# A change to a kernel

A Trainium2 kernel in raw Bass. Each change is traced through the code before it is run; then its result is given, and at the end why.

## The inputs

From the reference program:

~~~python
D_MODEL = 1024
BATCH = 1
SEQ = 256
DEPTH = 2
CTX_LEN = 256
GRID_W = 64
N_BRANCH = 3
BRANCH_W = D_MODEL // 2
RET_HEADS = 4
RET_DK = BRANCH_W // RET_HEADS
DIFF_HEADS = 4
DIFF_DV = BRANCH_W // DIFF_HEADS
DIFF_DQK = DIFF_DV // 2
MLP_GROUPS = 4
MLP_GW = BRANCH_W // MLP_GROUPS
CHUNK = 128
RET_CHUNK = 128
Q_BLOCK = 128
ROPE_BASE = 10000.0
EPS = 1e-6
KV_SIZES = (BRANCH_W, BRANCH_W, BRANCH_W, BRANCH_W)
REST_SIZES = (BRANCH_W,) * 7 + (N_BRANCH * D_MODEL,)
IN_SIZES = KV_SIZES + REST_SIZES
KV_COLS = 4 * BRANCH_W
IN_COLS = KV_COLS + 7 * BRANCH_W + N_BRANCH * D_MODEL
HEAD_DIM = 64
SB_HEADS = 8
FOX_HEADS = 8
DSA_HEADS = 8
DSA_KV_HEADS = 2
DSA_GROUP = DSA_HEADS // DSA_KV_HEADS
IDX_HEADS = 4
IDX_DIM = 64
BRANCH_WIDTH = SB_HEADS * HEAD_DIM
D_FF = 4 * D_MODEL
ROPE_THETA = 500000.0
ROT_DIM = HEAD_DIM // 4
TOPK_MAX = 256
NORM_EPS = 1e-6
COL_TOTAL = sum(COL_SIZES)
COL_SPLITS = tuple(sum(COL_SIZES[:i + 1]) for i in range(len(COL_SIZES) - 1))
def setup_inputs(seed=0):
    out = dict(first_inputs(seed))
    for name, value in second_inputs(seed + 1).items():
        if name != "x":
            out[name + "_2"] = value
    return out
def setup_inputs(seed=0):
    import zlib
    import numpy as np
    out = dict(_drawn_inputs(seed))
    spreads = {}
    factors = {'diff_lambda_k': 4.013, 'g_mix_2': 2.68, 'g_final_2': 2.712}
    for name, (base, spread) in spreads.items():
        noise = np.random.default_rng([zlib.crc32(name.encode()), seed]).standard_normal(out[name].shape)
        drawn = base * np.exp(spread * noise) if base else spread * noise
        out[name] = jnp.asarray(drawn.astype(out[name].dtype))
    for name, factor in factors.items():
        out[name] = (out[name] * factor).astype(out[name].dtype)
    return out
~~~

## The kernel

This version passes the check below. Parts that the changes do not touch are left out, as marked.

~~~python
import math
from contextlib import ExitStack, contextmanager
import numpy as np
import concourse.bass as bass
from concourse import mybir
F32, F32R, BF16, I32 = mybir.dt.float32, mybir.dt.float32r, mybir.dt.bfloat16, mybir.dt.int32
ACT, ALU, AX = mybir.ActivationFunctionType, mybir.AluOpType, mybir.AxisListType
P = 128
D = 1024
S = 256
TT = S // P
KT = D // P
CH = 512
SLAB_K = 2
MODZ, MODW, MODN = 8, 3, 256
SLOTS = 4
DEPTH = 2
W = 512
# ... lines 19 to 27 left out
PART = 32
PAIRS = H2 // 2
IN1 = 11 * W + 3 * D
QA, KA, VA, QB, KB, VB, FL, QC, KC, VC, QI, KI, WI, GL = np.cumsum(
    [0, W, W, W, W, W, W, NF, W, 128, 128, 256, 64, NI]).tolist()
IN2 = GL + 3 * D
RK, RV, DKc, DV, RQ, RG, DQ, DG, MU, MV, MG = (i * W for i in range(11))
# ... lines 35 to 37 left out
    def __call__(self, sem, n=1):
# ... lines 39 to 53 left out
def constants():
    p = np.arange(P)
    tok = np.arange(S, dtype=np.float32)
    rows, cols = (np.arange(S) // 64).astype(np.float32), (np.arange(S) % 64).astype(np.float32)
# ... lines 58 to 61 left out
        both = np.stack([np.cos(ang), np.sin(ang)], axis=1).astype(np.float32)
# ... lines 63 to 73 left out
    parts = dict(
        ident=np.eye(P, dtype=np.float32), pick=pick.reshape(P, -1), rope_r=angles(DK1), rope_d=angles(DH), reach=reach,
# ... lines 76 to 100 left out
def build(nc, g, out):
# ... lines 102 to 111 left out
    with ExitStack() as ctx:
        def sem(name):
            return ctx.enter_context(nc.semaphore(name))
# ... lines 115 to 132 left out
        tT = sb("tT", [P, 4, H1, S])
# ... lines 134 to 139 left out
        h_pairs = [[buf[:, 2 * q:2 * q + 2] for q in range(KT // 2)] for buf in (hhi, hlo)]
# ... lines 141 to 151 left out
        normed = sb_at("normed", [P, TT, D], F32, place["o"] + D * 4)
        cb = place["at"]
        state = sb("state", [P, H1, 2, DK1])
        cdkT = sb("cdkT", [P, H1, S])
# ... lines 156 to 173 left out
        modT = sb("modT", [P, 2, KT, 2])
# ... lines 175 to 179 left out
        ident, later, every, upto = cst["ident"], cst["later"], cst["every"], cst["upto"]
# ... lines 181 to 232 left out
        g_banks = ctx.enter_context(nc.psum_tensor("G", [P, 4, CH], F32))
        a_banks = ctx.enter_context(nc.psum_tensor("A", [P, 4, CH], F32))
        G = [g_banks[:, i] for i in range(4)]
        A = [a_banks[:, i] for i in range(4)]
# ... lines 237 to 240 left out
        HB_FIRST = [A[0], A[3], A[3], A[3]]
# ... lines 242 to 268 left out
        projected, evacuated, out_projected, out_evacuated = (sem(n) for n in (
            "projected", "evacuated", "out_projected", "out_evacuated"))
# ... lines 271 to 273 left out
        rms_ready, norm_ready, h_turned, h_high, h_split = (sem(n) for n in (
            "rms_ready", "norm_ready", "h_turned", "h_high", "h_split"))
# ... lines 276 to 280 left out
        roped, turned, turned_copied = sem("roped"), sem("turned"), sem("turned_copied")
        state_v, state_sum, state_copied = sem("state_v"), sem("state_sum"), sem("state_copied")
        ret_scores, ret_weights, ret_cross, cross_read, ret_out, ret_read = (sem(n) for n in (
            "ret_scores", "ret_weights", "ret_cross", "cross_read", "ret_out", "ret_read"))
        diff_scores, diff_max, diff_exp, diff_mixed, diff_aT, diff_out, diff_read = (sem(n) for n in (
            "diff_scores", "diff_max", "diff_exp", "diff_mixed", "diff_aT", "diff_out", "diff_read"))
# ... lines 287 to 293 stand in the diff
        branch_out, merged = sem("branch_out"), sem("merged")
        idx_dots, idx_relu, idx_summed = (sem(n) for n in ("idx_dots", "idx_relu", "idx_summed"))
        forget_in, forget_exp, forget_log, forget_ready, cum_out, cum_copied = (sem(n) for n in (
# ... lines 297 to 309 left out
        N_FIRST = sizes["ident"] + sizes["pick"]
# ... lines 311 to 323 left out
        GATE_HOMES = [RK, RQ, DKc, DQ, RV, DV]
# ... lines 325 to 332 left out
        def _(sp):
            w = Tally(sp)
            def slab(mat, row, col, slot, n=CH):
                sp.wait_ge(lo_ready, w(lo_ready))
                src = mat[bass.ds(row, SLAB_K * P), bass.ds(col, n)].rearrange("(k p) n -> p k n", p=P)
                sp.dma_start(raw[:, slot, :, 0:n], src).then_inc(raw_full[slot], 16)
# ... lines 339 to 345 left out
            def mod_slab():
# ... lines 347 to 350 left out
                if i < 4 * SLOTS:
                    h, part = divmod(q, 2)
                    src = flat["w_mod"][part * D // 2:(part + 1) * D // 2, h * D + c * MODN:h * D + (c + 1) * MODN]
                    if i >= MODZ:
                        sp.wait_ge(mod_used, w(mod_used))
                    sp.dma_start(modz[:, i % MODZ], src.rearrange("(k p) n -> p k n", p=P)).then_inc(modz_full[i % MODZ], 16)
                else:
                    src = flat["w_mod"][l * D + q * SLAB_K * P:l * D + (q + 1) * SLAB_K * P, c * CH:(c + 1) * CH]
                    src = src.rearrange("(k p) n -> p k n", p=P)
                    if i >= 4 * SLOTS + MODW:
                        sp.wait_ge(modw_used, w(modw_used))
                    sp.dma_start(modw[:, i % MODW], src).then_inc(modw_full[i % MODW], 16)
# ... lines 363 to 446 left out
        def _(act):
            w = Tally(act)
            def link(ins):
                ins.then_inc(act_step, 1)
                act.wait_ge(act_step, w(act_step))
            def split(slot, n=CH):
                act.wait_ge(raw_full[slot], w(raw_full[slot], 16))
                act.activation(whi[:, slot, :, 0:n], raw[:, slot, :, 0:n], ACT.Copy).then_inc(hi_ready, 1)
# ... lines 455 to 460 left out
            def evacuate(p, dst, func, scale=None, n=CH, beside=None):
                split_chunk_but_last(n, beside)
                for t in range(TT):
                    act.wait_ge(projected, w(projected))
                    act.activation(dst[t], G[2 * p + t][:, 0:dst[t].shape[-1]], func, scale=1.0 if scale is None else scale[t])\
                       .then_inc(evacuated, 1)
                split(SLOTS - 1, n)
                if beside is not None:
                    beside(SLOTS - 1)
# ... lines 470 to 486 left out
            def columns(dst, c):
                return [dst[:, t, bass.ds(c, CH)] for t in range(TT)]
# ... lines 489 to 493 left out
            def turned_high(scale, shift, banks=HB, quarters=range(4), high=h_pairs[0]):
                for q in quarters:
                    act.wait_ge(h_turned, w(h_turned))
# ... lines 497 to 502 left out
                    ins.then_inc(h_high, 1)
# ... lines 504 to 507 left out
            def copy_turned(dsts, scales):
                for n, (dst, scale) in enumerate(zip(dsts, scales)):
                    act.wait_ge(turned, w(turned))
                    act.activation(dst, A[n % 4][:, 0:dst.shape[-1]], ACT.Copy, scale=scale).then_inc(turned_copied, 1)
            def split_high(dsts, bank=0):
                for n, dst in enumerate(dsts, bank):
                    act.wait_ge(split_turned, w(split_turned))
                    act.activation(dst, A[n % 4][:], ACT.Copy).then_inc(split_hi, 1)
# ... lines 516 to 531 left out
            def square_sum(src, t, n):
                part = ss[:, 2 * n + t:2 * n + t + 1]
                act.activation(junk[:, n * CH:(n + 1) * CH], src, ACT.Square, accum_out=part).then_inc(squared, 1)
# ... lines 535 to 553 left out
            def merge(more, in_first, final=False, beside=None, first=0, edge=None):
# ... lines 555 to 582 left out
                for n in range(D // CH):
                    act.wait_ge(weights_used, w(weights_used))
                    split(2 * n)
                    for t in range(TT):
                        act.wait_ge(projected, w(projected))
                        act.activation(oproj[:, t, n * CH:(n + 1) * CH], G[2 * n + t][:], ACT.Copy).then_inc(out_evacuated, 1)
# ... lines 589 to 602 left out
            def mod_copy():
                act.wait_ge(mod_used, w(mod_used, SLOTS))
                act.activation(modrow[:], A[2][:, 0:MODN], ACT.Copy).then_inc(mod_copied, 1)
            def first_chunks():
                def next_split(n):
                    act.wait_ge(weights_used, w(weights_used))
                    split(n % SLOTS)
# ... lines 610 to 622 left out
                for n in (4, 5, 6):
                    next_split(n)
                mod_copy()
# ... lines 626 to 634 stand in the diff
                for c, col in enumerate((RK, RQ, DKc)):
                    for t in range(TT):
                        act.wait_ge(projected, w(projected))
                        act.activation(z[:, t, col:col + W], (G[0:2], G[2:4], A[0:2])[c][t][:], ACT.Copy).then_inc(evacuated, 1)
                    split((13 + c) % SLOTS)
            for n, (is_x, l, full) in enumerate(PASSES):
# ... lines 641 to 658 left out
                elif n == 2:
                    evacuate(0, columns(z, RK), ACT.Copy)
# ... lines 661 to 666 left out
                heads_dst = [((cdkT[:] if a == 2 and not is_x else tT[:, a])[:, 2 * b:2 * b + 2], DH ** -0.5 if a == 3 else 1.0)
                             for a in range(4) for b in range(2)]
                def copy_heads(g):
                    act.wait_ge(turned, w(turned))
                    dst, scale = heads_dst[g]
                    act.activation(dst.rearrange("p h s -> p (h s)"), A[g % 2][:], ACT.Copy, scale=scale).then_inc(turned_copied, 1)
                def beside_rv(s):
                    copy_heads(s)
                def beside_dv(s):
# ... lines 676 to 685 stand in the diff
                        decays((s + 2,), l)
                    elif s == SLOTS - 2:
# ... lines 688 to 693 left out
                elif n == 2:
                    evacuate(1, columns(z, RV), ACT.Copy)
                if n == 0:
                    act.wait_ge(evacuated, 2 * TT + 3 * TT)
# ... lines 698 to 704 left out
                def copy_states():
                    for b, bank in enumerate(STATE_BANKS[n]):
                        act.wait_ge(state_sum, w(state_sum))
                        act.activation(state[:, 2 * b:2 * b + 2].rearrange("p h d n -> p (h d n)"), bank[:], ACT.Copy,
# ... lines 709 to 711 left out
                elif n == 2:
                    evacuate(0, columns(z, DKc), ACT.Copy)
# ... lines 714 to 721 left out
                else:
                    evacuate(1, columns(z, DQ) if full else ctx_values, ACT.Copy, beside=beside_dq if full else beside_ctx_dv)
                if n == 0:
# ... lines 725 to 731 stand in the diff
                late_dst = [columns(z, c) for c in LATE + GATE_HOMES]
                if n == 0:
# ... lines 734 to 743 left out
                for h in range(H1):
# ... lines 745 to 756 left out
                    for t in range(TT):
                        act.wait_ge(diff_out, w(diff_out))
                        act.activation(o[:, 2, t, h * P:(h + 1) * P], G[t][:, 0:P], ACT.Copy).then_inc(diff_read, 1)
# ... lines 760 to 763 left out
                def silu(c):
                    act.activation(z[:, :, c:c + W], z[:, :, c:c + W], ACT.Silu).then_inc(gates_ready, 1)
                def sigmoid(c):
                    home = z[:, :, GATE_HOMES[c]:GATE_HOMES[c] + W]
                    act.activation(home, home, ACT.Sigmoid).then_inc(gates_ready, 1)
# ... lines 769 to 790 left out
                def beside_merge(u):
# ... lines 792 to 797 left out
                    if u == 2 and n < 2:
                        act.wait_ge(stream_scale, w(stream_scale))
                        for t in range(TT):
                            act.activation(normed[:, t], (cx if is_x else x)[:, t], ACT.Copy, scale=rstd[:, t:t + 1]).then_inc(norm_ready, 1)
# ... lines 802 to 824 left out
            def layer(l):
# ... lines 826 to 828 left out
                if l == 0:
                    for q in range(4):
                        act.wait_ge(h_turned, w(h_turned))
# ... lines 832 to 834 left out
                        ins.then_inc(h_high, 1)
# ... lines 836 to 856 left out
                def copy_weights(j):
                    act.wait_ge(sm_turned, w(sm_turned))
                    act.activation(tmp[:, j % 2, 1], PAIR[j % 2][:, :, 0:3 * P], ACT.Copy).then_inc(sm_copied, 1)
# ... lines 860 to 867 left out
                def outputs_high(j):
                    grp, q = divmod(j // 2, 2)
                    act.wait_ge(heads_out, w(heads_out))
                    act.activation(two_kt(ohi[:, grp], 4)[q], OUT[q][:], ACT.Copy).then_inc(split_hi, 1)
# ... lines 872 to 926 left out
                def squared_high(j):
                    for n in range(2):
                        act.wait_ge(ff_sq, w(ff_sq))
                        act.activation(squares_hi[j % 2][:, 2 * n:2 * n + 2], squares_of(j, n), ACT.Copy).then_inc(split_hi, 1)
                def step(j):
# ... lines 932 to 939 left out
                    else:
                        for n, pair in enumerate(UP_PAIRS):
                            act.wait_ge(up_done, w(up_done))
                            act.activation(frelu[:, n].rearrange("p (b s) -> p b s", b=2), pair[:, :, S:2 * S], ACT.Copy)                               .then_inc(up_copied, 1)
# ... lines 944 to 963 left out
                for t in range(TT):
# ... lines 965 to 972 left out
                    act.activation(x[:, t, 0:CH], frelu[:, t], ACT.Copy, scale=rstd[:, t:t + 1]).then_inc(out_scaled, 1)
# ... lines 974 to 978 left out
        def _(dve):
            w = Tally(dve)
            def link(ins):
                ins.then_inc(dve_step, 1)
                dve.wait_ge(dve_step, w(dve_step))
            def norm(src):
                dve.wait_ge(rms_ready, w(rms_ready))
                link(dve.reciprocal(rstd[:, 0:TT], rms[:, 0:TT]))
                for t in range(TT):
                    dve.tensor_scalar(normed[:, t], src[:, t], rstd[:, t:t + 1], None, ALU.mult).then_inc(norm_ready, 1)
            def stream_low(n, quarters):
                a = 0 if PASSES[n][0] else 1
                turned_low(lambda k: modT[:, 1, k, a:a + 1], lambda k: modT[:, 0, k, a:a + 1], HB_FIRST if n == 0 else HB_EDGE,
                           quarters, h_ctx_pairs if n == 2 else h_pairs)
            def turned_low(scale, shift, banks=HB, quarters=range(4), pairs=h_pairs):
                for q in quarters:
                    high, low = pairs[0][q], pairs[1][q]
                    dve.wait_ge(h_high, w(h_high))
                    parts = [(k, banks[q][:, (k % 2) * S:(k % 2 + 1) * S]) for k in range(2 * q, 2 * q + 2)]
                    if shift is not None:
# ... lines 999 to 1002 left out
                        ins = dve.tensor_tensor(low, both, high.bitcast(F32), ALU.subtract)
                    else:
                        for k, part in parts:
# ... lines 1006 to 1011 stand in the diff
            mods = {"n": 0}
            def mod_accs(c):
                return [(a, A[2 + a], modacc[:, a]) for a in range(2)] if c < 6 else [(0, A[c - 4], modacc[:, c - 6])]
            def mod_slab():
                i = mods["n"]
                mods["n"] += 1
                c, q = divmod(i, SLOTS)
# ... lines 1019 to 1033 left out
            def mod_slabs(count):
                for _ in range(count):
                    mod_slab()
# ... lines 1037 to 1051 left out
            def first_shift_scale(q):
                ks = slice(2 * q, 2 * q + 2)
                rows = A[2][:, MODN:MODN + 4 * KT].rearrange("p (c k a) -> p c k a", c=2, a=2)[:, :, ks]
# ... lines 1055 to 1068 left out
            def first_tile(l, b):
                dve.wait_ge(tile_turned, w(tile_turned))
                for q in range(2 * b, 2 * b + 2):
# ... lines 1072 to 1077 left out
                    ins.then_inc(h_split, 1)
            def second_tile_low(l):
                for q in range(4):
                    dve.wait_ge(h_high, w(h_high))
# ... lines 1082 to 1084 left out
                    ins.then_inc(h_split, 1)
# ... lines 1086 to 1104 left out
            def residual(src, splits):
                dve.wait_ge(gate_in, w(gate_in, 16))
                dve.wait_ge(h_split, splits)
# ... lines 1108 to 1120 left out
            def split_low(dst_hi, dst_lo, banks=A):
                for n, (hi, lo) in enumerate(zip(dst_hi, dst_lo)):
                    dve.wait_ge(split_hi, w(split_hi))
                    dve.tensor_tensor(lo, banks[n % len(banks)][:], hi.bitcast(F32), ALU.subtract).then_inc(split_lo, 1)
# ... lines 1125 to 1134 left out
            def turn_merged(part, n):
                dve.wait_ge(merged, w(merged, 3 * TT))
                home = a_banks[:, 2 * n:2 * n + 2].rearrange("p a (b t s) -> p (a b) t s", b=2, t=TT)
                for i in range(P // PART):
                    for j in range(P // PART):
                        rows, feats = slice(i * PART, (i + 1) * PART), slice(j * PART, (j + 1) * PART)
# ... lines 1141 to 1174 left out
            def decay_rates():
# ... lines 1176 to 1188 left out
                dve.tensor_tensor(lg[:].rearrange("p l d h -> p (l d h)"), t1, acc, ALU.subtract).then_inc(lg_ready, 1)
# ... lines 1190 to 1195 left out
            def lambdas():
                dve.wait_ge(lam_exp, w(lam_exp))
                for l in range(DEPTH):
                    start = 0.8 - 0.6 * math.exp(-0.3 * l)
                    link(dve.tensor_tensor(nlam[:, l:l + 1], lam[:, 2 * l + 1:2 * l + 2], lam[:, 2 * l:2 * l + 1], ALU.subtract))
                    link(dve.tensor_scalar(nlam[:, l:l + 1], nlam[:, l:l + 1], -start, None, ALU.add))
            def angles():
# ... lines 1203 to 1209 left out
                link(dve.tensor_scalar(ang[:, 3], ang[:, 3], big, None, ALU.subtract))
                turn = [6.28125, 0.00193500518798828125, 2 * math.pi - 6.28125 - 0.00193500518798828125]
                src = ang[:, 1]
                for c in turn:
                    link(dve.scalar_tensor_tensor(ang[:, 2], ang[:, 3], -c, src, ALU.mult, ALU.add))
                    src = ang[:, 2]
# ... lines 1216 to 1220 left out
            dve.wait_ge(params_in, w(params_in, 16))
            for n, (is_x, l, full) in enumerate(PASSES):
# ... lines 1223 to 1230 stand in the diff
                            dve.wait_ge(dve_step, w(dve_step))
                def decays(heads, l):
# ... lines 1233 to 1237 left out
                if n > 0:
                    stream_low(n, (None, (2, 3), (2, 3), (3,))[n])
                if n == 0:
                    dve.wait_ge(h_split, SLOTS)
                    mod_slabs(4)
# ... lines 1243 to 1246 left out
                def state_values():
                    dve.wait_ge(reach_ready, w(reach_ready))
                    for h in range(H1):
                        for t in range(TT):
                            dst = e[:, h % 2, t, h // 2 * 2 * DK1:]
                            for d in range(2):
                                ins = dve.tensor_scalar(dst[:, d * DK1:(d + 1) * DK1],
                                                        z[:, t, RV + h * DK1:RV + (h + 1) * DK1],
                                                        reachv[:, 2 * t, d, h:h + 1], None, ALU.mult)
                        ins.then_inc(state_v, 1)
                def state_values_from_bank():
                    homes = z[:, :, RQ:RQ + 4 * W].rearrange("p b (a n) -> p b a n", a=2)
                    dve.wait_ge(reach_ready, w(reach_ready))
                    for t in range(TT):
                        values = G[2 + t][:].rearrange("p (b a n) -> p b a n", b=2, a=2)
                        for d in range(2):
                            at = (t * 2 + d) * DK1
# ... lines 1264 to 1278 stand in the diff
                    decays((0, 1), l)
                    sum_rows(0)
                    decays((2, 3), l)
                    other_constants()
                    mod_slabs(4)
# ... lines 1284 to 1286 left out
                dve.wait_ge(evacuated, w(evacuated, 2 * TT if n < 3 else 0))
                if is_x:
                    for c, (col, heads, table) in enumerate(((RK, H1, rope_r), (RQ, H1, rope_r), (DKc, 2 * H1, rope_d),
                                                             (DQ, 2 * H1, rope_d))):
                        v = z[:, :, col:col + W].rearrange("p t (h c n) -> p t h c n", h=heads, c=2)
                        for t in range(TT):
                            dve.wait_ge(rope_in, w(rope_in))
                            cos, sin = (table[:, t, a].unsqueeze(1).to_broadcast([P, heads, W // 2 // heads]) for a in range(2))
                            x1, x2 = (G[2 * (c % 2) + t][:].rearrange("p (h c n) -> p h c n", h=heads, c=2)[:, :, a] for a in range(2))
                            s1, s2 = (rtmp[:, 2 * t + a, 0:W // 2].rearrange("p (h n) -> p h n", h=heads) for a in range(2))
# ... lines 1297 to 1300 left out
                            link(dve.scalar_tensor_tensor(x2, x2, factor, cos, ALU.mult, ALU.mult))
                            dve.tensor_tensor(v[:, t, :, 0], x1, s2, ALU.subtract)
                            dve.tensor_tensor(v[:, t, :, 1], x2, s1, ALU.add).then_inc(rope_done, 1)
# ... lines 1304 to 1315 stand in the diff
                        dve.wait_ge(modT_ready, w(modT_ready))
                        angles()
                    if n == 3:
# ... lines 1319 to 1321 left out
                    dve.wait_ge(evacuated, w(evacuated, 2 * TT))
                else:
                    dve.wait_ge(evacuated, w(evacuated, 5 * TT))
                    state_values()
                    dve.wait_ge(state_sum, w(state_sum, 2))
                    dve.wait_ge(evacuated, w(evacuated, TT))
# ... lines 1328 to 1336 stand in the diff
                    if i < H1:
                        dve.wait_ge(ret_scores, w(ret_scores))
                        dve.tensor_tensor(e[:, i % 2, 0], A[i % 2][:], decay[:, i], ALU.mult).then_inc(ret_weights, 1)
                    if n == 0:
# ... lines 1341 to 1344 left out
                        if i < H1:
                            mod_slabs(2)
# ... lines 1347 to 1386 left out
                def turn_weights():
                    homes = aT[:, :, 0:nk].rearrange("p t (b n) -> p t b n", n=P)
                    mixed = e[:, :, 0, 0:nk].rearrange("p t (b n) -> p t b n", n=P)
                    for i in range(P // PART):
                        for j in range(P // PART):
                            rows, keys = slice(i * PART, (i + 1) * PART), slice(j * PART, (j + 1) * PART)
# ... lines 1393 to 1435 left out
                for b, gate in ((0, RG), (2, DG), (1, MG)):
                    dve.wait_ge(gates_ready, w(gates_ready))
                    dve.tensor_tensor(o[:, b], o[:, b], z[:, :, gate:gate + W], ALU.mult).then_inc(branches_ready, 1)
# ... lines 1439 to 1457 left out
            def turn_heads(dst, col, blocks, width):
                for i in range(P // PART):
                    for j in range(P // PART):
                        rows, feats, at = slice(i * PART, (i + 1) * PART), slice(j * PART, (j + 1) * PART), j * PART % width
# ... lines 1462 to 1464 left out
            def layer(l):
# ... lines 1466 to 1475 left out
                dve.wait_ge(evacuated, w(evacuated, 2 * TT + 3 * TT))
# ... lines 1477 to 1489 left out
                for a, col in enumerate((QA, KA)):
                    dve.wait_ge(evacuated, w(evacuated, TT))
# ... lines 1492 to 1499 left out
                for a, col in enumerate((QB, KB), 2):
                    dve.wait_ge(evacuated, w(evacuated, TT))
# ... lines 1502 to 1506 left out
                dve.wait_ge(evacuated, w(evacuated, TT))
# ... lines 1508 to 1543 left out
                dve.tensor_tensor(negc[2 * PART:], negr[2 * PART:], negm[2 * PART:], ALU.subtract).then_inc(cum_copied, 1)
# ... lines 1545 to 1569 left out
                def turn_own(i, first, last):
                    own, home = (tmp[:, i % 2, a].rearrange("p b (n s) -> p (b n) s", n=3) for a in range(2))
                    for m in range(first, last):
                        rows, keys = (slice(q * PART, (q + 1) * PART) for q in divmod(m, P // PART))
# ... lines 1574 to 1576 left out
                for i in range(PAIRS + 2):
                    bank, own = PAIR[i % 2], tmp[:, i % 2]
                    if i < PAIRS:
# ... lines 1580 to 1583 left out
                        dve.tensor_tensor(parts[:, 0], own[:, 0], parts[:, 1].bitcast(F32), ALU.subtract).then_inc(sb_soft, 1)
# ... lines 1585 to 1635 left out
                def squared_low(j):
                    for n in range(2):
                        dve.wait_ge(split_hi, w(split_hi))
                        dve.tensor_tensor(squares_lo[j % 2][:, 2 * n:2 * n + 2], squares_of(j, n),
                                          squares_hi[j % 2][:, 2 * n:2 * n + 2].bitcast(F32), ALU.subtract).then_inc(split_lo, 1)
# ... lines 1641 to 1689 left out
        def _(pe):
# ... lines 1691 to 1695 left out
            def slab(banks, hi, lo, s, n=CH, tiles=TT, ready=projected, fresh=False, slot=None, free=None):
                pe.wait_ge(lo_ready, w(lo_ready))
                if fresh:
                    pe.wait_ge(h_split, w(h_split))
# ... lines 1700 to 1719 left out
            def turn_heads(blocks):
                count = (len(blocks) + 1) // 2
                for n in range(count):
                    if n >= 4:
                        pe.wait_ge(turned_copied, w(turned_copied))
# ... lines 1725 to 1727 left out
                    ins.then_inc(turned, 1)
                pe.wait_ge(turned_copied, w(turned_copied, min(count, 4)))
# ... lines 1730 to 1741 left out
            def turn_tokens(src, banks, quarters):
                for q in quarters:
# ... lines 1744 to 1747 left out
                    ins.then_inc(h_turned, 1)
# ... lines 1749 to 1754 left out
            def turn_second_tile():
                for q in range(4):
# ... lines 1757 to 1760 left out
                    ins.then_inc(h_turned, 1)
            def chunk_by_tile():
# ... lines 1763 to 1768 left out
                for s in range(2):
                    pe.wait_ge(lo_ready, w(lo_ready))
                    pe.wait_ge(h_split, w(h_split))
# ... lines 1772 to 1774 left out
                pe.wait_ge(h_split, w(h_split))
                part(0, 2)
                for s in range(SLOTS - 1):
                    pe.wait_ge(h_split, w(h_split, 2 if s == 0 else 1))
# ... lines 1779 to 1781 left out
                pe.wait_ge(h_split, w(h_split))
# ... lines 1783 to 1846 left out
            def mod_slab(bank):
                i = mods["n"]
                mods["n"] += 1
                c, q = divmod(i, SLOTS)
                pe.wait_ge(modz_full[i % MODZ], w(modz_full[i % MODZ], 16))
                h, part = divmod(q, 2)
# ... lines 1853 to 1857 left out
            def mod_turn(bank, src):
                turned_rows = bank[:, MODN:MODN + 4 * KT].rearrange("p (h q j a) -> p j q h a", h=2, j=2, a=2)
                for j in range(2):
                    ins = pe.matmul(turned_rows[:, j], src[:, j * P:(j + 1) * P], pick[:], start=True, stop=True, skip_group_check=True)
                ins.then_inc(mod_turned, 1)
            def first_chunks():
                def part(n, c, s, t, between=False):
                    bank = (G[0:2], G[2:4], A[0:2])[c][t]
                    for kk in range(SLAB_K):
# ... lines 1867 to 1869 left out
                        cols = slice(t * P, (t + 1) * P)
# ... lines 1871 to 1878 left out
                def next_turn(s):
                    if s > 0:
                        pe.wait_ge(modT_ready, w(modT_ready))
                    pe.wait_ge(mod_copied, w(mod_copied))
# ... lines 1883 to 1889 stand in the diff
                    next_mods(1)
                    spare_turns(4, lambda r: ident)
                pe.wait_ge(norm_ready, w(norm_ready, TT))
                turn_tokens(normed, HB_FIRST, (0,))
                next_mods(1)
                spare_turns(4, lambda r: ident)
                next_turn(0)
                turn_tokens(normed, HB_FIRST, (1,))
                spare_turns(16, lambda r: normed[:, 0, r % 8 * P:(r % 8 + 1) * P])
                for n, (c, s) in enumerate(QUARTERS):
                    pe.wait_ge(lo_ready, w(lo_ready))
                    if c == 0:
                        pe.wait_ge(h_split, w(h_split))
# ... lines 1903 to 1910 left out
                    if c == 0 and 0 < s < SLOTS - 1:
                        turn_tokens(normed, HB_FIRST, (s + 1,))
                        next_mods(SLOTS)
            def turn_rows(used, rows=2):
                pe.wait_ge(modw_used, w(modw_used, used))
                for a in range(rows):
                    for j in range(CH // P):
                        ins = pe.transpose(A[2 + a][:, j * P:(j + 1) * P], modacc[:, a, j * P:(j + 1) * P], ident)
# ... lines 1919 to 1966 left out
            for n, (is_x, l, full) in enumerate(PASSES):
                if n == 0:
                    first_chunks()
                elif n < 3:
                    pe.wait_ge(h_split, w(h_split, 2))
                    turn_tokens(normed, HB_EDGE, (2, 3))
                else:
                    pe.wait_ge(h_split, w(h_split))
                    turn_tokens(normed, HB_EDGE, (3,))
                if n < 3:
                    pe.sem_inc(evacuated, 2 * TT)
                h = h_ctx_pairs if n == 2 else h_pairs
                if n == 0:
                    w(evacuated, 3 * TT)
                for c in range(2 if n > 0 else 0):
                    if n in (1, 2):
                        pe.wait_ge(out_evacuated, w(out_evacuated, TT))
                    pe.wait_ge(evacuated, w(evacuated, TT))
                    for s in range(SLOTS):
                        slab(G[2 * c:2 * c + 2], *h, s, fresh=c == 0 and s >= 2, ready=rope_in if is_x else projected)
                def sum_states():
                    for h in range(H1):
                        pe.wait_ge(state_v, w(state_v))
                        for t in range(TT):
                            values = e[:, h % 2, t, h // 2 * 2 * DK1:(h // 2 + 1) * 2 * DK1] if full else z[:, h // 2, (RQ, DQ)[h % 2]:(RQ, DQ)[h % 2] + W].rearrange(
                                "p (t n) -> p t n", t=TT)[:, t]
                            ins = pe.matmul(STATE_BANKS[n][h // 2][:, h % 2 * 2 * DK1:(h % 2 + 1) * 2 * DK1],
                                            z[:, t, RK + h * DK1:RK + (h + 1) * DK1], values, start=t == 0, stop=t == TT - 1)
                        if h % 2 == 1:
                            ins.then_inc(state_sum, 1)
                def turn_group(bank, blocks):
                    for b, (c, h) in enumerate(blocks):
                        for t in range(TT):
                            ins = pe.transpose(bank[:, b * S + t * P:b * S + (t + 1) * P], z[:, t, c + h * P:c + (h + 1) * P], ident)
                    ins.then_inc(turned, 1)
                def head_group(g):
                    if g >= 2:
                        pe.wait_ge(turned_copied, w(turned_copied))
                    c = (RK, RQ, DKc, DQ)[g // 2]
                    turn_group(A[g % 2], [(c, g % 2 * 2), (c, g % 2 * 2 + 1)])
                def beside_values(c, s):
# ... lines 2008 to 2014 stand in the diff
                if n == 2:
                    chunk(G[0:2], *h, free=evacuated)
                    pe.wait_ge(x_updated, w(x_updated))
                    sum_states()
                    pe.wait_ge(evacuated, w(evacuated, TT))
                    for s in range(SLOTS):
                        slab(G[2:4], *h, s)
                        if s == 0:
                            pe.wait_ge(norm_ready, w(norm_ready, TT))
                            pe.wait_ge(state_copied, w(state_copied))
# ... lines 2025 to 2036 stand in the diff
                        banks = G[2 * (c % 2):2 * (c % 2) + 2]
                        pe.wait_ge(rope_done, w(rope_done, TT))
                        if n == 1 and c == 0:
                            pe.wait_ge(x_updated, w(x_updated))
                        for s in range(SLOTS):
                            slab(banks, *h_pairs, s, ready=rope_in if c < 2 else projected)
# ... lines 2043 to 2047 left out
                else:
                    for c in range(1, 4):
                        pe.wait_ge(evacuated, w(evacuated, TT))
                        for s in range(SLOTS):
                            slab(G[2 * (c % 2):2 * (c % 2) + 2], *h_pairs, s)
                            beside_values(c, s)
                            if (c, s) in ((1, 1), (3, 0)):
                                turn_rows(SLOTS)
# ... lines 2056 to 2062 stand in the diff
                    if n == 0 and i == 1:
                        pe.wait_ge(state_copied, w(state_copied, 2))
                    if i < H1:
# ... lines 2066 to 2080 left out
                    if i == 0:
                        pe.wait_ge(evacuated, w(evacuated, 2 * TT))
# ... lines 2083 to 2086 left out
                    if i >= 1:
# ... lines 2088 to 2091 left out
                        for t in range(TT):
                            for j in range(TT):
                                ins = pe.matmul(G[h % 2][:, t * P:(t + 1) * P], e[:, h % 2, 0, j * S + t * P:j * S + (t + 1) * P],
                                                z[:, j, RV + h * DK1:RV + (h + 1) * DK1], start=j == 0, stop=j == TT - 1)
# ... lines 2096 to 2098 left out
                if is_x:
                    pe.wait_ge(diff_heads, w(diff_heads))
# ... lines 2101 to 2149 left out
            def layer(l):
                pe.sem_inc(evacuated, 2 * TT)
                pe.wait_ge(evacuated, w(evacuated, TT))
# ... lines 2153 to 2161 left out
                for c in range(len(SECOND)):
                    p = (c + 1) % 2
                    pe.wait_ge(evacuated, w(evacuated, TT))
# ... lines 2165 to 2169 left out
                def rows(h):
# ... lines 2171 to 2177 left out
                pe.wait_ge(evacuated, w(evacuated, 2 * TT))
# ... lines 2179 to 2206 left out
                def head_values(j):
# ... lines 2208 to 2210 left out
                    for s in range(TT):
                        for b in range(2):
                            col = (VA + (2 * p + b) * DH, VB + (2 * p + b) * DH, VC + p // 2 * DH)[grp]
# ... lines 2214 to 2284 left out
                def up(j, slabs, fresh=False):
                    for s in slabs:
                        pe.wait_ge(lo_ready, w(lo_ready))
                        if fresh:
                            pe.wait_ge(h_split, w(h_split))
# ... lines 2290 to 2372 left out
~~~

## The check

Each version is built for the chip and then run in the instruction-level simulator with its race detector on. The run must end, and the outputs must be finite and agree with the reference within bounds. A version can fail by a data race, a semaphore race, a deadlock, NaN or inf, wrong values, a read of memory that it has not written, or a refusal by the build. The simulator fills memory that was never written with NaN and refuses most reads of bytes that still belong to an earlier tile.

## Change 1, to the kernel above

~~~diff
--- before.py
+++ after.py
@@ -287,7 +287,7 @@
         mlp_vn, mlp_mixed = sem("mlp_vn"), sem("mlp_mixed")
         stream_scale = sem("stream_scale")
         weights_turned = sem("weights_turned")
-        diff_heads = sem("diff_heads")
+        diff_heads, ret_heads, ctx_heads = sem("diff_heads"), sem("ret_heads"), sem("ctx_heads")
         branches_ready = sem("branches_ready")
         late_projected, late_evacuated, gates_ready = sem("late_projected"), sem("late_evacuated"), sem("gates_ready")
         split_turned, split_hi, split_lo = sem("split_turned"), sem("split_hi"), sem("split_lo")
@@ -626,9 +626,10 @@
                 quarter(2)
                 act.dma_start(const[:, N_FIRST:], g["p_const"][:, N_FIRST:]).then_inc(consts_in, 16)
                 tables(0)
-                for n in (7, 8, 9):
+                for n in (7, 8):
                     next_split(n)
                 mod_copy()
+                next_split(9)
                 quarter(3)
                 for n in (10, 11, 12):
                     next_split(n)
@@ -676,10 +677,6 @@
                     for g in ((4,), (5,), (6, 7), ())[s]:
                         copy_heads(g)
                 def beside_ctx_dv(s):
-                    if 0 < s < SLOTS - 1:
-                        act.wait_ge(turned, w(turned))
-                        act.activation(cdkT[:, 2 * s - 2:2 * s].rearrange("p h s -> p (h s)"), A[2 - s][:], ACT.Copy)\
-                           .then_inc(turned_copied, 1)
                     stream_high(3, (s,)) if s < SLOTS - 1 else None
                 def beside_dq(s):
                     if s < SLOTS - 2:
@@ -725,7 +722,7 @@
                     act.wait_ge(lam_dot, w(lam_dot))
                     act.activation(lam[:], lam[:], ACT.Exp).then_inc(lam_exp, 1)
                 if full:
-                    evacuate(0, columns(z, RV), ACT.Copy, beside=beside_rv)
+                    evacuate(0, columns(z, RV), ACT.Copy, beside=beside_rv if n < 3 else None)
                     evacuate(1, columns(z, DV) if is_x else ctx_values, ACT.Copy, beside=None if is_x else beside_dv)
                     if n == 0:
                         act.dma_start(x[:], g["x"][0].rearrange("(t p) d -> p t d", p=P)).then_inc(x_in, 16)
@@ -1006,6 +1003,16 @@
                             ins = dve.scalar_tensor_tensor(low[:, k % 2], part, scale(k), high[:, k % 2].bitcast(F32),
                                                            ALU.mult, ALU.subtract)
                     ins.then_inc(h_split, 1)
+            def first_stream_low():
+                dve.wait_ge(h_turned, w(h_turned))
+                for k in range(2):
+                    part = slice(k * S, (k + 1) * S)
+                    ins = dve.tensor_scalar(A[1][:, part], HB_FIRST[0][:, part], modT[:, 1, k, 1:2], modT[:, 0, k, 1:2],
+                                            ALU.mult, ALU.add)
+                link(ins)
+                dve.wait_ge(h_high, w(h_high))
+                dve.tensor_tensor(h_pairs[1][0], A[1].rearrange("p (k s) -> p k s", k=2), h_pairs[0][0].bitcast(F32),
+                                  ALU.subtract).then_inc(h_split, 1)
             def token_scale():
                 dve.wait_ge(rms_ready, w(rms_ready))
                 dve.reciprocal(rstd[:, 0:TT], rms[:, 0:TT]).then_inc(rstd_ready, 1)
@@ -1223,8 +1230,10 @@
                 if n == 0:
                     for q in range(SLOTS):
                         first_shift_scale(q)
-                        stream_low(0, (q,))
-                        if q == 0:
+                        if q > 0:
+                            stream_low(0, (q,))
+                        else:
+                            first_stream_low()
                             decay_rates()
                             dve.memset(modG[:], 0.0)
                             dve.memset(modsum[:], 0.0).then_inc(dve_step, 1)
@@ -1264,15 +1273,27 @@
                             reach = reachv[:, 2 * t, d].rearrange("p (b a) -> p b a", a=2).unsqueeze(3)
                             ins = dve.tensor_tensor(homes[:, :, :, at:at + DK1], values, reach.to_broadcast([P, 2, 2, DK1]), ALU.mult)
                     ins.then_inc(state_v, H1)
+                def turn_block(home, col, m):
+                    rows, feats = (slice(q * PART, (q + 1) * PART) for q in divmod(m, P // PART))
+                    return dve.transpose(home[feats].rearrange("p h (t s) -> p t h s", t=TT)[:, :, :, rows],
+                                         z[rows, :, col:col + W].rearrange("p t (h f) -> p t h f", f=P)[:, :, :, feats])
+                def turn_retention_heads(a):
+                    for m in range(16):
+                        ins = turn_block(tT[:, a], (RK, RQ)[a], m)
+                    ins.then_inc(ret_heads, 1)
                 if n == 2:
                     residual(x, 3 * SLOTS)
                     decays((0,), l)
                     dve.wait_ge(evacuated, w(evacuated, 4 * TT))
                     state_values_from_bank()
                     norm(x)
+                    dve.wait_ge(evacuated, w(evacuated, TT))
+                    for m in range(16):
+                        ins = turn_block(cdkT, DKc, m)
+                    ins.then_inc(ctx_heads, 1)
                     dve.wait_ge(state_sum, w(state_sum, 2))
                     stream_low(3, (0, 1, 2))
-                    w(evacuated, 2 * TT)
+                    w(evacuated, TT)
                     continue
                 if n == 0:
                     dve.wait_ge(tables_in, w(tables_in, 16 * N_TABLE[l]))
@@ -1304,12 +1325,15 @@
                         dve.wait_ge(rope_done, w(rope_done, TT))
                         if n == 3 and c == 0:
                             decays((2,), l)
+                        if n == 3 and c == 0:
+                            turn_retention_heads(0)
                         if n == 1 and c == 2:
                             mod_slabs(1)
                             sum_rows(4)
-                        mod_slabs((1, 2, 2, 2)[c] if n == 1 else (0, 0, 2, 6)[c])
+                        mod_slabs((1, 2, 2, 2)[c] if n == 1 else (0, 2, 2, 4)[c])
                         if n == 3 and c == 2:
                             decays((3,), l)
+                            turn_retention_heads(1)
                     if n == 1:
                         sum_rows(5)
                         shift_scale(mod_rows(2, 4), 1).then_inc(modT_ready, 1)
@@ -1328,9 +1352,7 @@
                 def turn_diff_heads(part):
                     for m in range(DEALT[part], DEALT[part + 1]):
                         a, col = ((2, DKc), (3, DQ))[m // 16]
-                        rows, feats = (slice(q * PART, (q + 1) * PART) for q in divmod(m % 16, 4))
-                        ins = dve.transpose(tT[feats, a].rearrange("p h (t s) -> p t h s", t=TT)[:, :, :, rows],
-                                            z[rows, :, col:col + W].rearrange("p t (h f) -> p t h f", f=P)[:, :, :, feats])
+                        ins = turn_block(tT[:, a], col, m % 16)
                     if part == H1 - 1:
                         ins.then_inc(diff_heads, 1)
                 for i in range(H1 + 1):
@@ -1883,7 +1905,7 @@
                     mod_turn(A[2], modrow)
                 def spare_turns(count, src):
                     for r in range(count):
-                        pe.transpose(A[1][:, r % 4 * P:(r % 4 + 1) * P], src(r), ident)
+                        pe.transpose(G[0][:, r % 4 * P:(r % 4 + 1) * P], src(r), ident)
                 pe.wait_ge(silu_c, w(silu_c))
                 pe.wait_ge(ident_in, w(ident_in, 16))
                 for _ in range(SLOTS - 1):
@@ -2008,7 +2030,8 @@
                     if c == 2:
                         if s == 0 and n == 0:
                             pe.wait_ge(decay_built, w(decay_built, H1))
-                        head_group(s)
+                        if n < 3:
+                            head_group(s)
                     if c == 3 and not is_x:
                         for g in ((4,), (5,), (6, 7), ())[s]:
                             head_group(g)
@@ -2025,12 +2048,10 @@
                         elif s < SLOTS - 1:
                             if s == 1:
                                 pe.wait_ge(state_copied, w(state_copied))
-                            turn_group(A[2 - s], [(DKc, 2 * s - 2), (DKc, 2 * s - 1)])
                             if s == 2:
                                 pe.wait_ge(h_split, w(h_split))
                         if s < SLOTS - 1:
                             turn_tokens(normed, HB_EDGE, (s,))
-                    pe.wait_ge(turned_copied, w(turned_copied, 2))
                     continue
                 elif is_x:
                     for c in range(4):
@@ -2056,7 +2077,11 @@
                 if n == 0:
                     pe.wait_ge(rows_summed, w(rows_summed, 2))
                 rkT, rqT, dkT, dqT = (tT[:, a] for a in range(4))
-                pe.wait_ge(turned_copied, w(turned_copied, 2))
+                if n < 3:
+                    pe.wait_ge(turned_copied, w(turned_copied, 2))
+                else:
+                    pe.wait_ge(ret_heads, w(ret_heads, 2))
+                    pe.wait_ge(ctx_heads, w(ctx_heads))
                 if n == 0:
                     sum_states()
                 for i in range(H1 + 1):
~~~

### Trace

1. The hunks, in order.
- H1: three semaphores: `diff_heads`, new `ret_heads`, new `ctx_heads`.
- H2 (ScalarE, `first_chunks`): `mod_copy()` now comes before `next_split(9)`; touches `weights_used`, `mod_used`, `mod_copied`, A[2].
- H3 (ScalarE, n=2): two copies A[1], A[0] to `cdkT` removed, with two `turned` waits and two `turned_copied` increments.
- H4 (ScalarE): `beside_rv` dropped at n=3: four `copy_heads`.
- H5, H6 (VectorE): `first_stream_low` for q=0; reads A[0], writes and reads A[1]; waits `h_turned`, `h_high`; increments `h_split`.
- H7 (VectorE): `turn_block`, `turn_retention_heads`; at n=2 z[DKc] is transposed into `cdkT`; `evacuated` tally split.
- H8 (VectorE, n=3): `tT[:, 0]` turned at c=0, `tT[:, 1]` at c=2; `mod_slabs` counts (0,0,2,6) become (0,2,2,4).
- H9: `turn_diff_heads` calls `turn_block`.
- H10 (TensorE): `spare_turns` target A[1] becomes G[0].
- H11: `head_group(s)` only for n<3.
- H12 (n=2): two `turn_group` calls and `wait_ge(turned_copied, +2)` removed.
- H13: at n=3 TensorE waits `ret_heads` 2 and `ctx_heads` 1.

2. `turned` and `turned_copied` at n=2. Removed: two `turn_group` increments, two ScalarE waits on `turned`, two ScalarE increments of `turned_copied`, one TensorE wait of +2. Both pairs fall by 2 together.

3. The same at n=3. ScalarE loses `copy_heads(0..3)`: 4 waits on `turned`, 4 increments. TensorE loses `head_group(0..3)`: 4 `turned` increments and waits on `turned_copied` at g=2 and g=3, one each, plus the final +2: total 4. Balanced. The call of `beside_values` in the `is_x` branch lies in omitted lines 2043 to 2047.

4. `ret_heads` gets one increment at c=0 and one at c=2 of n=3; TensorE waits 2. `ctx_heads` gets one at n=2; TensorE waits 1 at n=3. Both come from the VectorE queue alone. Could VectorE wait on TensorE work placed after these waits? The increments precede the rope of c=3, which needs only slabs issued before the waits. No cycle.

5. `turn_retention_heads`. z[RK] is written by `tensor_tensor(v[:, t, :, 1], ...).then_inc(rope_done, 1)`, and `dve.wait_ge(rope_done, w(rope_done, TT))` precedes the turn at c=0; RQ is roped at c=1, read at c=2. Shapes: `tT[:, a]` is [P, 4, 256]; `home[feats]` rearranged and cut to `rows` is [32, 2, 4, 32]; the z side is [32, 2, 4, 32]. m=0 gives rows 0:32, feats 0:32; m=6 rows 32:64, feats 64:96; m=15 both 96:128. This is the operand form that H9 removes verbatim from `turn_diff_heads`, 32×32 blocks, SBUF to SBUF. Is `tT[:, 0]` free at c=0 of n=3? Its last readers are the n=1 score matmuls; `rope_in` at n=3 rides on later matmuls, and the Trainium skill ("TensorE: Matmul & The Clock Gate") states that matmuls complete in program order. What else occupies `tT`'s bytes is in omitted lines.

6. `cdkT` at n=2. ScalarE evacuates RK, RV, DKc, ctx_values, TT each. TensorE adds 2·TT up front. VectorE's 4·TT covers RK and RV; the new +TT is met only by the two DKc evacuations, as ScalarE is their only further source. Old tally 4+2, new 4+1+1 in units of TT: equal. The n=1 readers of `cdkT` precede the projections that feed those evacuations. Layout [feature, head, token] matches the removed `turn_group`.

7. Removed with H12: the `turned_copied` wait guarded A[0], A[1] against ScalarE reads that no longer exist. The `state_copied` waits at s=0 and s=1 stay, so the state banks remain guarded. A cycle from the new `evacuated` wait? TensorE at s=0 of the last chunk waits `norm_ready`; `norm(x)` stands before the new wait. The DKc evacuation needs only `chunk(G[0:2], ...)`, issued earlier. Closed.

8. `mod_slabs` at n=3 still totals 8. The two moved to c=1 wait on DMA ring slots freed by `modw_used`; the body is in omitted lines 1019 to 1033. Its banks are A[2], A[3]; `STATE_BANKS` is not printed.

9. H10. G[0] is first written by `part` for c=0, t=0. All `spare_turns` calls precede the `QUARTERS` loop, and `first_chunks` opens the kernel, so no other engine touches G[0] yet. The `start` flag of the first matmul is in omitted lines; A[1], the old target, is likewise an accumulator (c=2, t=1) in the same `part`, so it began on transposed data too. With spare turns gone from A[1], VectorE owns A[1] until c=2.

10. A[1] against c=2. VectorE's last read of A[1] carries `h_split`; TensorE's first trip has c=0 and waits `h_split` before any `part`. c=2 matmuls follow. Ordered. Inside VectorE, `link(ins)` separates the write of A[1] from the read. The final `tensor_tensor` has one PSUM input; fp32 writes to PSUM are legal. `modT` comes from `first_shift_scale(0)`, whose ending is omitted.

11. A[0] in `first_stream_low`. Old code: `dve.wait_ge(h_high, w(h_high))` came first, then the reads of `banks[q]`, so ScalarE had finished with A[0]. New code waits `h_turned` ≥ 1 only, and reads `HB_FIRST[0][:, part]`, which is A[0], columns 0:256 and 256:512, all 128 partitions. ScalarE's `turned_high` for quarter 0 waits the same `act.wait_ge(h_turned, w(h_turned))` and must read the turned block in A[0] to form `h_pairs[0][0]`, then increments `h_high`. VectorE waits `h_high` only after both `tensor_scalar` instructions. Does anything order the two readers? ScalarE also needs `modT_ready`, raised by `first_shift_scale(0)` directly before; both engines are released together. No printed semaphore runs from these VectorE reads to ScalarE: `dve_step` is private. The Trainium skill ("PSUM — Partial Sum Buffer") states that any two engines on one bank and quadrant at once collide, a ScalarE read with a VectorE read included. The activation lines 497 to 502 and `quarter` are omitted, but the changed ScalarE hunks add no wait. The two reads of A[0] are unordered.

12. `h_turned` tally on VectorE: this is its first printed wait there, value 1, met by the first `turn_tokens` increment. `h_high` and `h_split` counts for q=0 remain one each.

13. H2. `mod_copy` waits `mod_used` +4, from `next_mods(SLOTS)` after (c=0, s=1). Moving it ahead of split 9 could hang if those slabs came after a trip needing split 9. `QUARTERS` is omitted; the earlier `mod_copy` after splits 4 to 6 suggests the slabs follow within three trips. Left open, possible only.

14. Weighing. Counts balance in steps 2 to 6. The unordered ScalarE and VectorE reads of bank A[0] in step 11 exist on every schedule, at the first quarter of the first pass, ahead of the possible hang of step 13 and of the n=2 and n=3 changes. The forecast is a PSUM bank conflict reported as a data race.

Verdict before the run: it fails with a data race (chance of passing: 30 in 100).

### Result

The version failed with a data race.

~~~text
PsumBankConflict: PSUM bank conflict (core 0): DVE READ(A) and the earlier Activation READ(A) both use PSUM bank 4, partitions 0-31, and nothing orders them: the earlier instruction is Activation instruction #10 and engine DVE is only synchronized with Activation instructions through #8.
Prior Instruction I-1445 : ACT Activation wait:S[h_turned]>=1 out=[dt.float32r@hparts_63_set:[[4096, 128], [1, 256]]] in=[dt.float32@A_set:[[2048, 128], [1, 256]], dt.float32@modT_101_set+1:[[32, 128], [1, 1]], dt.float32@modT_101_set+17:[[32, 128], [1, 1]], 0] func=ActivationFunctionType.Identity 
Current Instruction I-4233 : DVE TensorScalarPtr wait:S[h_turned]>=1 out=[dt.float32@A_set+512:[[2048, 128], [1, 256]]] in=[dt.float32@A_set:[[2048, 128], [1, 256]], dt.float32@modT_101_set+17:[[32, 128], [1, 1]], dt.float32@modT_101_set+1:[[32, 128], [1, 1]]] op0=AluOpType.mult reverse0=False op1=AluOpType.add reverse1=False apply_transpose=False is_tensor_scalar_addr=False is_scalar_tensor_tensor=False is_tensor_tensor_scan=False negate_second_output=False 
~~~

## Trying a fix

Step 11 found it: VectorE's TensorScalarPtr and ScalarE's Identity activation both start at `h_turned>=1` and read A[0], PSUM bank 4. VectorE's `h_high` wait must precede its two `tensor_scalar` reads, where it also covers the `h_turned` wait.

~~~diff
--- before.py
+++ after.py
@@ -1005,5 +1005,5 @@
                     ins.then_inc(h_split, 1)
             def first_stream_low():
-                dve.wait_ge(h_turned, w(h_turned))
+                dve.wait_ge(h_high, w(h_high))
                 for k in range(2):
                     part = slice(k * S, (k + 1) * S)
@@ -1011,5 +1011,4 @@
                                             ALU.mult, ALU.add)
                 link(ins)
-                dve.wait_ge(h_high, w(h_high))
                 dve.tensor_tensor(h_pairs[1][0], A[1].rearrange("p (k s) -> p k s", k=2), h_pairs[0][0].bitcast(F32),
                                   ALU.subtract).then_inc(h_split, 1)
~~~

`h_high` is raised after ScalarE's reads of A[0], so VectorE's reads follow them, as in the old code. The counts of `h_high` and `h_split` stay one each, and no cycle appears because ScalarE needs only `h_turned` and, likely, `modT_ready`. The fault came early in the run, so the moved `mod_copy()`, the spare turns in G[0] and the head turns of passes 2 and 3 remain untested; they carry most of the risk. Chance of passing: 75 in 100.

The patched version passed the check.

The pass confirms that the `h_high` wait, placed before both `tensor_scalar` reads, closes the reported pair; it is a cure in the simulator (not run on a chip). The `h_turned` wait became redundant because `turned_high` waits for `h_turned` before it raises `h_high`, as its printed lines show. The call that runs it for quarter 0, and the forecast's `modT_ready`, rest on left-out lines. The forecast's word "untested" was too wide for the spare turns. TensorE issues every `spare_turns` call but the last before `next_turn(0)`, whose result the `modT` of the failing read needs, so those turns had run in G[0] before the failure. Only their order against the later work on G[0] was still open. VectorE's scaling no longer overlaps ScalarE's in quarter 0, so staging through A[1] loses that use. The other hunks passed only together, with no run testing one alone.

## Why change 1 failed

The deciding rule stands in the Trainium skill ("PSUM — Partial Sum Buffer"): two engines must not touch one bank and quadrant at once, reads against reads included. Before the change, `stream_low(0, (q,))` reached A[0] only behind the `h_high` wait in `turned_low`. A chip would be harmed where the reads overlap in time: the same page reports status 1004 and wrong read data.

The trace in hindsight. Step 11 decided it. It inferred ScalarE's read of A[0] from the omitted body of `turned_high`; the message shows that read. One detail of step 13 is false: the moved `mod_copy()` is the last one in ScalarE's `first_chunks`, right before `quarter(3)` in the old order, so by the printed loop it is fed by the last `next_mods(SLOTS)`, which follows (c=0, s=2), not (c=0, s=1). Step 13 left a hang open on a guess about `QUARTERS`; the patched version keeps the moved call, and no hang arose in the simulator. Steps 3, 5, 8, 9 and 10 also rested on omitted lines; the patched version keeps the changes they examined.

To carry over. When a VectorE read of a PSUM bank is moved ahead of a wait on a semaphore that ScalarE raises, check whether ScalarE reads the same bank and quadrant behind the same producer's semaphore; two such reads by different engines need an order between them, separate banks, or separate quadrants of one bank.
